# A change to a kernel

A Trainium2 kernel in Tile. Each change is traced through the code before it is run; then its result is given, and at the end why.

## The inputs

From the reference program:

~~~python
D_MODEL = 1024
BATCH = 1
SEQ = 512
DEPTH = 2
GRID_W = 64
CTX_LEN = 256
GLA_HEADS = 4
GLA_DK = 48
GLA_DV = 96
GLA_RANK = 16
GLA_TAU = 16.0
GLA_CHUNK = 64
SWA_HEADS = 6
SWA_KV_HEADS = 2
HEAD_DIM = 64
WINDOW = 128
Q_BLOCK = 128
ROPE_BASE = 10000.0
POOL_WINDOWS = (2, 4, 8, 16)
POOL_GROUP = 64
D_FF = 2816
CONV_W = 3
EPS = 1e-6
NEG_INF = -1e30
GLA_QK = GLA_HEADS * GLA_DK
GLA_V = GLA_HEADS * GLA_DV
SWA_Q = SWA_HEADS * HEAD_DIM
SWA_KV = SWA_KV_HEADS * HEAD_DIM
POOL_W = len(POOL_WINDOWS) * POOL_GROUP
MIX_W = GLA_V + SWA_Q + POOL_W
IN_SPLITS = (GLA_QK, GLA_QK, GLA_V, GLA_V, GLA_RANK, GLA_RANK, SWA_Q, SWA_KV, SWA_KV, POOL_W)
IN_W = GLA_QK * 2 + GLA_V * 2 + GLA_RANK * 2 + SWA_Q + SWA_KV * 2 + POOL_W
kernel_name = 'hybrid_gla_swa_pool_prefix_dit'
F32 = jnp.float32
_drawn_inputs = setup_inputs
def setup_inputs(seed: int = 0) -> dict:
    key = jax.random.key(seed)
    ks = jax.random.split(key, 24)
    D = D_MODEL
    nrm = lambda k, shape: jax.random.normal(k, shape, F32)
    return {
        'x': nrm(ks[0], (BATCH, SEQ, D)),
        'c': nrm(ks[1], (BATCH, D)),
        'ctx': nrm(ks[2], (BATCH, CTX_LEN, D)),
        'c_ctx': nrm(ks[3], (D,)),
        'w_ada': nrm(ks[4], (DEPTH, D, 6 * D)) * (0.5 * D ** -0.5),
        'b_ada': nrm(ks[5], (DEPTH, 6 * D)) * 0.02,
        'norm1_g': 1.0 + 0.02 * nrm(ks[6], (DEPTH, D)),
        'w_in': nrm(ks[7], (DEPTH, D, IN_W)) * D ** -0.5,
        'gla_w_dec': nrm(ks[8], (DEPTH, 2, GLA_RANK, GLA_QK)) * GLA_RANK ** -0.5,
        'gla_b_dec': nrm(ks[9], (DEPTH, 2, GLA_QK)) * 0.1,
        'gla_norm_g': 1.0 + 0.02 * nrm(ks[10], (DEPTH, GLA_DV)),
        'q_norm_g': 1.0 + 0.02 * nrm(ks[11], (DEPTH, HEAD_DIM)),
        'k_norm_g': 1.0 + 0.02 * nrm(ks[12], (DEPTH, HEAD_DIM)),
        'sink_logit': nrm(ks[13], (DEPTH, SWA_HEADS)),
        'pool_w': nrm(ks[14], (DEPTH, len(POOL_WINDOWS), POOL_GROUP, POOL_GROUP)) * POOL_GROUP ** -0.5,
        'pool_scale': 1.0 + 0.1 * nrm(ks[15], (DEPTH, POOL_W)),
        'w_out': nrm(ks[16], (DEPTH, MIX_W, D)) * MIX_W ** -0.5,
        'norm2_g': 1.0 + 0.02 * nrm(ks[17], (DEPTH, D)),
        'w_up': nrm(ks[18], (DEPTH, D, 2 * D_FF)) * D ** -0.5,
        'conv_w': nrm(ks[19], (DEPTH, CONV_W, 2 * D_FF)) * CONV_W ** -0.5,
        'conv_b': nrm(ks[20], (DEPTH, 2 * D_FF)) * 0.02,
        'w_down': nrm(ks[21], (DEPTH, D_FF, D)) * D_FF ** -0.5,
    }
def setup_inputs(seed=0):
    import zlib
    import numpy as np
    out = dict(_drawn_inputs(seed))
    spreads = {}
    factors = {'norm1_g': 7.06,
     'gla_b_dec': 7.427,
     'gla_norm_g': 8.0,
     'q_norm_g': 8.0,
     'k_norm_g': 8.0,
     'sink_logit': 8.0,
     'pool_scale': 2.859,
     'norm2_g': 6.532,
     'conv_b': 6.944}
    for name, (base, spread) in spreads.items():
        noise = np.random.default_rng([zlib.crc32(name.encode()), seed]).standard_normal(out[name].shape)
        drawn = base * np.exp(spread * noise) if base else spread * noise
        out[name] = __import__('jax').numpy.asarray(drawn.astype(out[name].dtype))
    for name, factor in factors.items():
        out[name] = (out[name] * factor).astype(out[name].dtype)
    return out
~~~

## The kernel

This version passes the check below. Parts that the changes do not touch are left out, as marked.

~~~python
from contextlib import ExitStack
import concourse.bass as bass
import concourse.tile as tile
from concourse import mybir
from concourse._compat import with_exitstack
F32 = mybir.dt.float32
F32R = mybir.dt.float32r
BF16 = mybir.dt.bfloat16
I32 = mybir.dt.int32
U8 = mybir.dt.uint8
AF = mybir.ActivationFunctionType
ALU = mybir.AluOpType
AX = mybir.AxisListType
D = 1024
KD = 8
# ... lines 16 to 21 left out
HG = 4
DK = 48
DV = 96
GQ, GK, GV, GG, ZF, AQ, AV, PU = 0, 192, 384, 768, 1152, 1184, 1696, 1824
# ... lines 26 to 32 stand in the diff
CTX = slice(513, 769)
def tok(t):
    b = 128 * t if t < 4 else 513 + 128 * (t - 4)
    return slice(b, b + 128)
# ... lines 37 to 40 left out
def trunk_kernel(ctx: ExitStack, tc: tile.TileContext, a, out, dbg=None):
    nc = tc.nc
    V, A, G, T = nc.vector, nc.scalar, nc.gpsimd, nc.tensor
    const = ctx.enter_context(tc.tile_pool(name="const", bufs=1))
    slabs = ctx.enter_context(tc.tile_pool(name="slabs", bufs=NSLAB))
    tiny = ctx.enter_context(tc.tile_pool(name="tiny", bufs=6))
    psum = ctx.enter_context(tc.tile_pool(name="psum", bufs=1, space=bass.MemoryType.PSUM))
    dram = ctx.enter_context(tc.tile_pool(name="dr", bufs=1, space=bass.MemoryType.DRAM))
    def slab(dt=F32, w=SW, name="sl"):
        return slabs.tile([128, w], dt, tag="s", name=name)
    class Ring:
        def __init__(self, pool, n, w, dt, name):
            self.t = [pool.tile([128, w], dt, name=f"{name}{i}") for i in range(n)]
            self.i = -1
# ... lines 55 to 61 stand in the diff
    tk2 = Ring(const, 2, 384, F32, "tk2")
    tdg = Ring(const, 2, 128, F32, "tdg")
    bb = Ring(psum, 2, 1024, F32, "bb")
    scp = psum.tile([128, 1024], F32, name="scp")
    msc = [psum.tile([128, 512], F32, name=f"msc{i}") for i in range(2)]
    bb3 = [bb.t[0], bb.t[1], scp]
# ... lines 68 to 72 left out
        if dbg is not None and name in dbg:
            nc.sync.dma_start(out=dbg[name], in_=ap)
    ident = const.tile([128, 128], F32, name="ident")
    nc.sync.dma_start(out=ident, in_=a["k_ident"])
    ones = const.tile([128, 128], F32, name="ones")
    V.memset(ones, 1.0)
    identb = const.tile([128, 128], BF16, name="identb")
    V.tensor_copy(identb, ident)
    bandb = const.tile([128, 2, 128], BF16, name="bandb")
    band32 = tkr()[:, 0:256]
    G.dma_start(out=band32, in_=a["k_band"])
    V.tensor_copy(bandb.rearrange("p a b -> p (a b)"), band32)
    tri = const.tile([128, 1024], U8, name="tri")
    tri32 = tkr()
    G.dma_start(out=tri32, in_=a["k_tri"])
    for i in range(2):
        V.tensor_copy(tri[:, 512 * i:512 * i + 512], tri32)
    scanm = const.tile([128, 512], F32, name="scanm")
    G.dma_start(out=scanm, in_=a["k_scan"])
    rope_c = const.tile([128, 4, 64], F32, name="rope_c")
    G.dma_start(out=rope_c, in_=a["k_cos"].rearrange("(t p) d -> p t d", p=128))
    rope_s = const.tile([128, 4, 64], F32, name="rope_s")
    G.dma_start(out=rope_s, in_=a["k_sin"].rearrange("(t p) d -> p t d", p=128))
    zbuf = [const.tile([128, 1024], F32, name=f"zbuf{i}") for i in range(1)]
# ... lines 97 to 109 left out
    xdram = dram.tile([KD, 128, XW], F32, name="xdram")
# ... lines 111 to 115 left out
        V.tensor_scalar(t.bitcast(I32), v.bitcast(I32), 1, None, op0=ALU.logical_shift_right)
        V.tensor_scalar(y.bitcast(I32), t.bitcast(I32), -1, 0x5F3759DF, op0=ALU.mult, op1=ALU.add)
        V.tensor_scalar(h, v, -0.5, None, op0=ALU.mult)
        for _ in range(3):
# ... lines 120 to 125 left out
        V.tensor_scalar(v, ss, inv_n, EPS, op0=ALU.mult, op1=ALU.add)
        return newton(v)
    nosync = mybir.DependencyInfo(mybir.DependencyClass.NoSync, mybir.DependencyReason.DATA)
    def after(inst, prev):
        def raw(x):
            return getattr(x, "ins", x)
        tc.add_manual_dep(raw(inst), raw(prev).name, nosync, reason="buffer order")
        return inst
    def transpose(out_ap, in_ap):
        T.transpose(out_ap, in_ap, ident)
    steps = []
    def step(fn, job=None):
        steps.append((job, fn))
# ... lines 139 to 154 left out
    def split(src, n=1024):
        hi, lo = whi(), wlo()
# ... lines 157 to 159 left out
    def wjob(*parts, n=1024):
        def load():
            st = wst()
            for view, src in parts:
                nc.sync.dma_start(out=view(st), in_=src)
            return split(st, n)
        return load
# ... lines 167 to 173 left out
    def kview(nk, n):
        return lambda st: st[:, 0:nk * n].rearrange("p (k n) -> p k n", k=nk)
    def rows(w, r0, nk, c0, n):
        return w[r0:r0 + 128 * nk, c0:c0 + n].rearrange("(k p) n -> p k n", p=128)
    def pairjob(w, half, c0, c1):
        if c1 == c0 + 128:
            return wjob((kview(4, 256), rows(w, 512 * half, 4, c0, 256)))
        return wjob(
            (lambda st: kview(4, 256)(st)[:, :, 0:128], rows(w, 512 * half, 4, c0, 128)),
            (lambda st: kview(4, 256)(st)[:, :, 128:256], rows(w, 512 * half, 4, c1, 128)),
        )
# ... lines 185 to 188 left out
    LATG = (slice(0, 512), LAT)
# ... lines 190 to 192 left out
    def ada_prep():
# ... lines 194 to 199 left out
        pt = msc[0][:, 0:128]
# ... lines 201 to 204 left out
    def ada_steps(l, q0, q1, ps):
        res = []
        bank = ps
        ps = ps[:, 0:256]
        def mk(kt):
            def fn(st):
                busy.add(id(bank)) if kt < KD - 1 else busy.discard(id(bank))
                for i in range(4):
                    T.matmul(ps[32 * i:32 * i + 32, :], cT[:, kt, :], st[:, 256 * i:256 * i + 256],
                             start=kt == 0, stop=kt == KD - 1, tile_position=(0, 32 * i))
                if kt == KD - 1:
                    sb = tkr()[:, 0:256]
                    V.tensor_copy(sb, ps)
                    for b in range(2):
                        transpose(ps[:, 128 * b:128 * b + 128], sb[:, 128 * b:128 * b + 128])
                    pv = ps.rearrange("p (b i s) -> p s i b", b=2, i=4)
                    for h, q in enumerate((q0, q1)):
                        for s in range(2):
                            V.tensor_tensor(modT[l][:, s, q:q + 4].rearrange("p (i b) -> p i b", b=2),
                                            pv[:, s, 2 * h:2 * h + 2],
                                            vecT[l][:, q:q + 4].rearrange("p (i b) -> p i b", b=2), op=ALU.add)
                        v, k0 = q // 8, q % 8
                        if v in (1, 4):
                            n = v // 3
                            g = vecT[l][:, 48 + 8 * n + k0:52 + 8 * n + k0]
                            for s in range(2):
                                V.scalar_tensor_tensor(amod[l][:, s, n, k0:k0 + 4], in0=modT[l][:, s, q:q + 4],
                                                       scalar=1.0, in1=g, op0=ALU.add, op1=ALU.mult)
            return fn
        for kt in range(KD):
            w = a["w_ada"][l, 128 * kt:128 * kt + 128]
            if q1 == q0 + 4:
                job = rawjob((lambda st: st, w[:, 128 * q0:128 * q0 + 1024]))
            else:
                job = rawjob((lambda st: st[:, 0:512], w[:, 128 * q0:128 * q0 + 512]),
                             (lambda st: st[:, 512:1024], w[:, 128 * q1:128 * q1 + 512]))
            res.append((job, mk(kt)))
        return res
    filler, filler1 = [], []
    def tick(n=1, f=filler):
        for _ in range(n):
            if f:
                job, fn = f.pop(0)
                step(fn, job)
    def load_vectors(l):
        st, s2 = tkr(), tkr()
        G.dma_start(out=st[0:NV, 0:128], in_=a["k_vecs"][l])
        G.dma_start(out=s2[0:66, 0:128], in_=a["k_cw"][l, 0:66])
        G.dma_start(out=s2[0:66, 128:256], in_=a["k_cw"][l, 66:132])
        pt = msc[1]
# ... lines 255 to 261 left out
        G.dma_start(out=wd, in_=a["k_wd"][l])
        G.dma_start(out=pw, in_=a["k_pw"][l])
        G.dma_start(out=gqk, in_=a["k_gqk"][l:l + 1, :].partition_broadcast(128))
        G.dma_start(out=sink, in_=a["sink_logit"][l:l + 1, :].partition_broadcast(128))
        V.tensor_scalar(nsink, sink, -1.0, None, op0=ALU.mult)
    def make_h(l, n, xs, rs, table, with_ctx=True):
# ... lines 268 to 276 left out
        for k in range(KD):
            t = slab(name="ht")
            hi = slab(F32R, name="hhi")
            lo = slab(F32R, name="hlo")
# ... lines 281 to 296 left out
    def acc_stats(acc, nt):
        pt = msc[1]
# ... lines 299 to 314 left out
    def load_x():
# ... lines 316 to 319 left out
        for t in range(6):
# ... lines 321 to 323 left out
            pt = bb3[t % 3]
# ... lines 325 to 330 left out
            V.tensor_tensor(ss[:, t:t + 1], h[:, 0:1], h[:, 1:2], op=ALU.add)
            for k in range(KD):
                (V.tensor_copy if k % 4 else A.copy)(xs[k][:, tok(t)], pt[:, 128 * k:128 * k + 128])
        st0["ss"] = ss
        st0["xs"] = xs
    def layer(l):
# ... lines 337 to 341 left out
        w_in = a["w_in"][l]
        def norm1():
# ... lines 344 to 346 left out
            for k in range(KD):
                G.dma_start(out=xdram[k], in_=st0["xs"][k][:, 0:XW])
            st0["xs"] = None
        step(norm1)
        def tm_chunk(key, ci, widths):
            def fn(hi, lo):
                ps = s[key] = bb3
                hh, hl = s["h"]
                order = [(k, t) for k in range(2) for t in toks] if ci < 3 else [(k, t) for t in toks for k in range(2)]
                for k, t in order:
# ... lines 357 to 360 left out
                    T.matmul(o, hh[kk][:, tok(t)], hi[:, 512 * k + c0:512 * k + c1], start=st, stop=False)
                    T.matmul(o, hh[kk][:, tok(t)], lo[:, 512 * k + c0:512 * k + c1], start=False, stop=False)
                    T.matmul(o, hl[kk][:, tok(t)], hi[:, 512 * k + c0:512 * k + c1], start=False, stop=sp)
            return fn
# ... lines 365 to 371 stand in the diff
            if last:
                V.memset(ssq[:, 32:48], 1.0)
            for t in toks:
                c0 = 0 if (full or t < 4) else 384
                pv = s["g1"][t // 2][:, 512 * (t % 2) + c0:512 * (t % 2) + 512]
                raw = slab(name="raw")
                A.copy(raw[:, c0:512], pv)
                sq = slab(name="qsq")
                A.activation(sq[:, c0:512], pv, func=AF.Square)
                V.tensor_reduce(ssq[:, 8 * t + c0 // 64:8 * t + 8],
                                sq[:, c0:512].rearrange("p (h d) -> p h d", d=64), axis=AX.X, op=ALU.add)
# ... lines 383 to 385 left out
            s["KT"] = [slab(F32R, name="KT") for _ in range(4)]
        step(prep_a)
        def prep_b(t):
            def fn():
                h0 = 0 if (full or t < 4) else 6
                raw = s["raw"].pop(t)
# ... lines 392 to 395 left out
                V.tensor_tensor(r3, r3, rsb, op=ALU.mult)
                G.tensor_tensor(raw[:, c0:512], raw[:, c0:512], gqk[:, c0:512], op=ALU.mult)
                y = raw
                if t < 4:
# ... lines 400 to 402 left out
                    G.tensor_tensor(m[:, 0:512].rearrange("p (h d) -> p h d", d=64), r3, sb, op=ALU.mult)
                    V.tensor_tensor(r3, r3, cb, op=ALU.mult)
                    m4 = m[:, 0:512].rearrange("p (b f i) -> p b f i", f=2, i=16)
                    r4 = raw[:, 0:512].rearrange("p (b f i) -> p b f i", f=2, i=16)
                    V.tensor_tensor(r4, r4, m4[:, :, ::-1, :], op=ALU.add)
                if h0 == 0:
# ... lines 409 to 411 left out
                    A.copy(q4[:, :, 0, :], yq)
                    V.tensor_tensor(q4[:, :, 1, :], yq, q4[:, :, 0, :].bitcast(F32), op=ALU.subtract)
                    QT = slab(F32R, name="QT")
                    for h0, nq in ((0, 4), (4, 2)):
                        pt = msc[0]
                        for h in range(nq):
                            transpose(pt[:, 128 * h:128 * h + 128],
                                      qs[:, 128 * (h0 + h):128 * (h0 + h) + 128].bitcast(F32))
                        A.copy(QT[:, 128 * h0:128 * (h0 + nq)], pt[:, 0:128 * nq])
# ... lines 421 to 424 left out
                for f in range(2):
                    A.copy(k4[:, :, f, :], yk)
                for f in range(2):
                    V.tensor_tensor(k4[:, :, 2 + f, :], yk, k4[:, :, f, :].bitcast(F32), op=ALU.subtract)
                pt = msc[0]
                for i in range(4):
                    transpose(pt[:, 128 * i:128 * i + 128], ks[:, 128 * i:128 * i + 128].bitcast(F32))
                for i in range(4):
                    (A.copy if i % 2 else V.tensor_copy)(s["KT"][i][:, 128 * t:128 * t + 128],
                                                         pt[:, 128 * i:128 * i + 128])
            return fn
        for ci in range(4):
# ... lines 437 to 452 stand in the diff
            if i not in s["mix"]:
                s["mix"][i] = slab(name="mix")
            return s["mix"][i]
        def att_loc(t):
            return list(range(max(0, t - 1), min(3, t + 1) + 1)) if t < 4 else []
        def att_score(t, j, g):
            def fn():
# ... lines 460 to 471 left out
                if loc:
                    o = scp[:, base:512]
                    r = slice(128 * loc[0], 128 * loc[0] + wl)
                    T.matmul(o, q, k0[:, r], start=True, stop=False)
                    nm = [(0, 0)] * (loc[0] < t) + [(len(loc) - 1, 1)] * (loc[-1] > t)
                    T.matmul(o, q, k1[:, r], start=False, stop=not nm)
                    for i, (b, side) in enumerate(nm):
                        T.matmul(scp[:, base + 128 * b:base + 128 * b + 128], identb, bandb[:, side, :],
                                 start=False, stop=i == len(nm) - 1)
                o = scp[:, 512:768]
                T.matmul(o, q, k0[:, 512:768], start=True, stop=False)
                T.matmul(o, q, k1[:, 512:768], start=False, stop=True)
                mx = tiny.tile([128, 1], F32, tag="mx", name="mx")
                V.tensor_reduce(mx, scp[:, base:768], axis=AX.X, op=ALU.max)
                V.tensor_scalar(negm[:, g:g + 1], mx, -0.125, nsink[:, h:h + 1], op0=ALU.mult, op1=ALU.min)
                p = slab(name="P")
                A.activation(p[:, 0:wl + 256], scp[:, base:768], func=AF.Exp, bias=negm[:, g:g + 1], scale=0.125,
                             accum_out=ls[:, g:g + 1])
                st["P"].append(p)
            return fn
        def att_value(t, j):
            def fn():
                st = s.pop(("att", t, j))
# ... lines 495 to 498 left out
                V.tensor_tensor(es, negm, sink[:, j:6:3], op=ALU.add)
                A.activation(es, es, func=AF.Exp)
                V.tensor_tensor(ls, ls, es, op=ALU.add)
# ... lines 502 to 504 left out
                for g in range(2):
                    V.tensor_scalar(P[g][:, 0:w], P[g][:, 0:w], rl[:, g:g + 1], None, op0=ALU.mult)
                    p = slab(name="PT")
                    for b0 in range(0, len(keys), 4):
                        pt = msc[0] if id(msc[1]) in busy else msc[g]
                        nb = min(4, len(keys) - b0)
                        for i in range(nb):
                            transpose(pt[:, 128 * i:128 * i + 128], P[g][:, 128 * (b0 + i):128 * (b0 + i) + 128])
                        (A.copy if g == 0 else V.tensor_copy)(p[:, 128 * b0:128 * (b0 + nb)], pt[:, 0:128 * nb])
                    PT.append(p)
# ... lines 515 to 521 stand in the diff
                    s["QT"].pop(t)
            return fn
        def fm_chunk(key, half, gr, done, ring=bb):
            def fn(hi, lo):
                if half == 0:
                    s[key] = [ring() for _ in range(2)]
                hh, hl = s["h"]
                order = [(k, m) for k in range(4) for m in range(2)] if half == 0 else \
                    [(k, m) for m in range(2) for k in range(4)]
                for k, m in order:
                    kk = 4 * half + k
                    c = 256 * k + 128 * m
                    acc3(s[key][m], hi[:, c:c + 128], lo[:, c:c + 128], hh[kk], hl[kk], gr,
                         kk == 0, kk == KD - 1)
                    if kk == KD - 1:
                        done(m, s[key][m])
            return fn
        both = (LATG, CTXPG)
        qg = both if full else (LATG,)
        kqw = XW
        qw = XW if full else 512
        def kq_job(half, c0, zcol):
            def load():
                st = wst()
                v = st[:, 0:896].rearrange("p (k n) -> p k n", k=4)
                nc.sync.dma_start(out=v[:, :, 0:192], in_=rows(w_in, 512 * half, 4, c0, 192))
                if zcol is not None:
                    nc.sync.dma_start(out=v[:, :, 192:224], in_=rows(w_in, 512 * half, 4, zcol, 32))
                hi, lo = whi(), wlo()
# ... lines 551 to 553 left out
                ih = A.copy(blk(hi, 0, 4, 0, 48), src)
                il = V.tensor_tensor(blk(lo, 0, 4, 0, 48), src, blk(hi, 0, 4, 0, 48).bitcast(F32), op=ALU.subtract)
                for x, i in ((hi, ih), (lo, il)):
                    after(G.memset(blk(x, 2 if zcol is not None else 0, 4, 48, 64).bitcast(F32), 0.0), i)
# ... lines 558 to 570 left out
        back = []
        for half in range(2):
            back.append((kq_job(half, GK, ZF), fm_chunk("kk", half, both, keep("k", kqw))))
        for half in range(2):
            back.append((kq_job(half, GQ, None), fm_chunk("qq", half, qg, keep("q", qw))))
        s["sg"] = {}
        def gate(i):
            def fn(m, ps):
                e = slab(name="sge")
                t = slab(name="sg")
                A.activation(e[:, 0:qw], ps[:, 0:qw], func=AF.Exp, scale=-1.0)
                G.tensor_scalar(e[:, 0:qw], e[:, 0:qw], 1.0, None, op0=ALU.add)
                V.reciprocal(e[:, 0:qw], e[:, 0:qw])
                V.scalar_tensor_tensor(t[:, 0:qw], in0=ps[:, 0:qw], scalar=vecT[l][:, 114 + i[m]:115 + i[m]],
                                       in1=e[:, 0:qw], op0=ALU.mult, op1=ALU.mult)
                s["sg"][i[m]] = t
            return fn
        s["pu"] = {}
        def keep_pu(i, ps):
            t = slab(name="pu")
            nseg = ((0, 8), (520, 528), (784, 792)) if full else ((0, 8), (520, 528))
            ic = A.copy(t[:, 8:520], ps[:, 0:512])
            for b0, b1 in nseg:
                after(G.memset(t[:, b0:b1], 0.0), ic)
            if full:
                A.copy(t[:, 528:784], ps[:, 513:769])
            s["pu"][i] = t
            s["pu_i"] = ic
        def pool_branch(i):
            def fn():
                n = 792 if full else 528
                u = s["pu"][i]
                inv = slab(name="inv")
                after(G.dma_start(out=inv[:, 0:n], in_=a["k_inv"][i][:, 0:n]), s["pu_i"])
                cur = u
                lv = 1
                tiles = {}
                lo_, hi_ = 0, n
# ... lines 609 to 632 stand in the diff
                    T.matmul(ps[:, 512:768], pw[:, i, :], m[:, 528:784], start=True, stop=True)
                    rr.append((slice(512, 768), CTX))
                mx_ = mix_tile(6 + i)
                sc = vecT[l][:, 108 + i:109 + i]
                for p, x in rr:
# ... lines 638 to 661 stand in the diff
            if i < len(pairs):
# ... lines 663 to 683 stand in the diff
                t2 = slab(name="la2")
                A.activation(t1[:, 0:XW], z[:, 0:XW], func=AF.Abs, bias=bcol)
                A.activation(t1[:, 0:XW], t1[:, 0:XW], func=AF.Exp, scale=-1.0)
                A.activation(t1[:, 0:XW], t1[:, 0:XW], func=AF.Ln, bias=1.0)
                V.tensor_scalar(t2[:, 0:XW], z[:, 0:XW], bcol, 0.0, op0=ALU.add, op1=ALU.min)
                G.tensor_tensor(t2[:, 0:XW], t2[:, 0:XW], t1[:, 0:XW], op=ALU.subtract)
                B = t1
                for x, n in ((LAT, 512), (CTX, 256)):
                    if d == 0:
                        V.tensor_tensor_scan(B[:, x], scanm[:, 0:n], t2[:, x], 0.0, op0=ALU.mult, op1=ALU.add)
                    else:
                        V.tensor_tensor_scan(B[:, x][:, ::-1], scanm[:, 0:n], t2[:, x][:, ::-1], 0.0,
                                             op0=ALU.mult, op1=ALU.add)
                s["B"][d, pr] = B
            return fn
        s["dk"] = {}
        s["KE"] = {}
        s["ke"] = {}
        def kend(d, pr):
            def fn():
                B = s["B"][d, pr]
                e0 = 63 if d == 0 else 0
                dk = tiny.tile([128, 12], F32, tag=f"dk{d}{pr}", name="dk", bufs=1)
                A.activation(dk[:, 0:8], B[:, e0:512:64], func=AF.Exp, scale=1.0 / 16)
                A.activation(dk[:, 8:12], B[:, 513 + e0:769:64], func=AF.Exp, scale=1.0 / 16)
                s["dk"][d, pr] = dk
                t = slab(name="ke")
                for x, n in ((LAT, 8), (CTX, 4)):
                    b3 = B[:, x].rearrange("p (c i) -> p c i", i=64)
                    V.tensor_tensor(t[:, x].rearrange("p (c i) -> p c i", i=64),
                                    b3[:, :, e0:e0 + 1].to_broadcast([128, n, 64]), b3, op=ALU.subtract)
                    A.activation(t[:, x], t[:, x], func=AF.Exp, scale=1.0 / 16)
# ... lines 716 to 731 stand in the diff
            def fn():
                n = 4 if part == 0 else 8
                off = 8 if part == 0 else 0
                if part == 0 and i == 0:
                    for d in range(2):
# ... lines 737 to 744 stand in the diff
                    t, r = c // 2, c % 2
# ... lines 746 to 754 stand in the diff
                            if part == 0 and j < n:
                                cc = j if d == 0 else n - 1 - j
                                return s["SC"][d][:, 384 * pr + 96 * cc:384 * pr + 96 * cc + 96]
                            j = 0 if part == 0 else j
                            cc = j if d == 0 else 7 - j
                            return s["SL"][d, pr][:, 96 * cc:96 * cc + 96]
                        if part == 0 and i == 0:
                            V.tensor_copy(slot(1), upd)
                        else:
                            V.scalar_tensor_tensor(slot(i + 1), in0=slot(i), scalar=s["dk"][d, pr][:, c:c + 1],
                                                   in1=upd, op0=ALU.mult, op1=ALU.add)
            return fn
        s["qd"], s["ki"] = {}, {}
        def qdec(d, pr):
            def fn():
                B = s["B"].pop((d, pr))
                ki = slab(name="ki")
                qd = slab(name="qd")
                regs = (LAT, CTX) if full else (LAT,)
                for x in regs:
                    A.activation(ki[:, x], B[:, x], func=AF.Exp, scale=-1.0 / 16)
                    G.tensor_tensor(ki[:, x], ki[:, x], s["k"][pr][:, x], op=ALU.mult)
                    A.activation(qd[:, x], B[:, x], func=AF.Exp, scale=1.0 / 16)
                    iq = V.scalar_tensor_tensor(qd[:, x], in0=s["q"][pr][:, x], scalar=DK ** -0.5, in1=qd[:, x],
                                           op0=ALU.mult, op1=ALU.mult)
                s["qd"][d, pr] = qd
                s["ki"][d, pr] = ki
                s["qd_i"] = iq
            return fn
        def gla_score(t):
            def fn():
                for par in range(2):
                    for d in range(2):
                        for pr in range(2):
                            c = 512 * par + 256 * d + 128 * pr
                            T.matmul(scp[:, c:c + 128], s["ki"][d, pr][64 * par:64 * par + 64, tok(t)],
                                     s["qd"][d, pr][64 * par:64 * par + 64, tok(t)], start=True, stop=True)
                z = zbuf[0]
                V.copy_predicated(z, tri, scp)
                sm = tkr()
                z3 = z.rearrange("p (a d n) -> p a d n", a=2, d=2)
                V.tensor_tensor(sm.rearrange("p (a n) -> p a n", a=2), z3[:, :, 0, :], z3[:, :, 1, :], op=ALU.add)
                s["sm", t] = sm
            return fn
        def gla_out(t):
            def fn():
                sm = s.pop(("sm", t))
                raw, sq = tk2(), tk2()
                ss = tiny.tile([128, 4], F32, tag="gss", name="gss")
                for par in range(2):
                    o = msc[par]
                    for pr in range(2):
# ... lines 807 to 813 stand in the diff
                            for d in range(2):
                                if t < 4:
                                    S_ = s["SL"][d, pr][:, 96 * c:96 * c + 96]
                                else:
# ... lines 818 to 821 left out
                                todo.append((r, d, c, S_))
                        for i, (r, d, c, S_) in enumerate(todo):
                            T.matmul(o[64 * r:64 * r + 64, oc:oc + 96],
# ... lines 825 to 832 left out
                V.tensor_reduce(ss, sq.rearrange("p (h v) -> p h v", v=96), axis=AX.X, op=ALU.add)
                rs = rstd(ss, 1.0 / DV)
                r3 = raw.rearrange("p (h v) -> p h v", v=96)
                V.tensor_tensor(r3, r3, rs.unsqueeze(2).to_broadcast([128, 4, 96]), op=ALU.mult)
                pt = msc[0]
                for i in range(3):
                    transpose(pt[:, 128 * i:128 * i + 128], raw[:, 128 * i:128 * i + 128])
                for i in range(3):
# ... lines 841 to 852 stand in the diff
                gu.append(gla_score(gt[i]))
            if i > 0:
                gu.append(gla_out(gt[i - 1]))
        w_out = a["w_out"][l]
        def outjob(part, c0):
            if part == 0:
                return wjob(
                    (lambda st: kview(4, 256)(st)[0:64, 0:3, :],
                     w_out[384:576, c0:c0 + 256].rearrange("(k p) n -> p k n", p=64)),
                    (lambda st: kview(4, 256)(st)[64:128, 0:3, :],
                     w_out[576:768, c0:c0 + 256].rearrange("(k p) n -> p k n", p=64)),
                    (lambda st: kview(4, 256)(st)[:, 3, :], w_out[768:896, c0:c0 + 256]),
                )
            return wjob((lambda st: kview(4, 256)(st)[:, 0, :], w_out[896:1024, c0:c0 + 256]),
                        (lambda st: kview(4, 256)(st)[:, 1:4, :], rows(w_out, 0, 3, c0, 256)))
        kmap = ((3, 4, 5, 6), (7, 0, 1, 2))
        og = (LATG, CTXG) if full else (LATG,)
        regs = [(0, slice(0, 512), LAT)] + ([(1, slice(512, 768), CTX)] if full else [])
        xregs = [LAT, CTX] if full else [LAT]
        def reload():
            xs = []
# ... lines 874 to 880 stand in the diff
        def residual(m, ps, gi):
            x = s["xs"][m]
            for g, p, r in regs:
                V.scalar_tensor_tensor(x[:, r], in0=ps[:, p], scalar=modT[l][:, g, 8 * gi + m:8 * gi + m + 1],
                                       in1=x[:, r], op0=ALU.mult, op1=ALU.add)
        def mix_split(kk):
            w = XW if full else 512
            f = s["mix"].pop(kk)
            hi, lo = slab(F32R, name="mixh"), slab(F32R, name="mixl")
            for x in xregs:
                A.copy(hi[:, x], f[:, x])
                V.tensor_tensor(lo[:, x], f[:, x], hi[:, x].bitcast(F32), op=ALU.subtract)
            s["mixh"][kk], s["mixl"][kk] = hi, lo
        s["mixh"], s["mixl"] = {}, {}
        def out_chunk(mp, part):
            def fn(hi, lo):
                if mp == 0:
                    for kk in kmap[part]:
                        mix_split(kk)
                pss = [bb() for _ in range(2)]
                for m in range(2):
                    for i, kk in enumerate(kmap[part]):
                        c = 256 * i + 128 * m
                        acc3(pss[m], hi[:, c:c + 128], lo[:, c:c + 128], s["mixh"][kk], s["mixl"][kk], og,
                             i == 0, i == 3)
                    residual(2 * mp + m, pss[m], 2)
# ... lines 907 to 918 stand in the diff
            rs = rstd(ss, 1.0 / D)
            s["mixh"] = s["mixl"] = None
            s["h"] = make_h(l, 1, s["xs"], rs, "silu_and_others", with_ctx=full)
            s["act"] = {}
# ... lines 923 to 925 left out
        step(norm2)
# ... lines 927 to 929 left out
        def conv(m_tile, ps):
# ... lines 931 to 935 left out
            if full:
                for (p, x), w in zip(((slice(0, W - 1), slice(1, W)), (slice(1, W), slice(0, W - 1))), (w0, w2)):
                    V.scalar_tensor_tensor(t[:, x], in0=ps[:, p], scalar=w, in1=t[:, x], op0=ALU.mult, op1=ALU.add)
            else:
                for (p, x), w in zip(rr, (w0, w2)):
                    V.scalar_tensor_tensor(t[:, x], in0=ps[:, p], scalar=w, in1=t[:, x], op0=ALU.mult, op1=ALU.add)
            return t
        def up_done(j):
            def fn(m, ps):
# ... lines 945 to 947 left out
                ta, tg = s.pop("ta"), conv(KF + j, ps)
                A.activation(tg[:, 0:W], tg[:, 0:W], func=AF.Silu)
                G.tensor_tensor(ta[:, 0:W], ta[:, 0:W], tg[:, 0:W], op=ALU.mult)
                hi = slab(F32R, name="ahi")
                lo = slab(F32R, name="alo")
                A.copy(hi[:, 0:W], ta[:, 0:W])
                V.tensor_tensor(lo[:, 0:W], ta[:, 0:W], hi[:, 0:W].bitcast(F32), op=ALU.subtract)
# ... lines 955 to 978 left out
        def out_rows(m):
            x = s["xs"][m]
            pt = msc[m % 2]
# ... lines 982 to 987 left out
        def down(j0, nk, final):
            for mp in range(4):
                step(down_chunk(j0, nk, mp, final), wjob((kview(nk, 256), rows(w_down, 128 * j0, nk, 256 * mp, 256)), n=256 * nk))
                tick(1, filler1)
# ... lines 992 to 994 left out
        for gi, nk in enumerate(FF_GROUPS):
# ... lines 996 to 999 left out
            if gi == len(FF_GROUPS) - 1:
# ... lines 1001 to 1004 left out
                step(alloc_acc)
            down(j0, nk, gi == len(FF_GROUPS) - 1)
            j0 += nk
        if not last:
            def next_stats():
                for k in range(KD):
                    G.memset(s["xs"][k][:, 512:770:257], 0.0)
# ... lines 1012 to 1016 left out
            step(next_stats)
    step(ada_prep)
    step(lambda: load_vectors(0))
    step(load_x)
    for hf in range(2):
# ... lines 1022 to 1029 stand in the diff
        layer(l)
    run_steps()
_INS = ["x", "c", "ctx", "c_ctx", "w_ada", "w_in", "sink_logit", "w_out", "w_up", "w_down"]
def _layout(inputs):
# ... lines 1034 to 1064 left out
    same = (i[:, None] // 64) == (i[None, :] // 64)
# ... lines 1066 to 1074 left out
    inv = np.power(f(10000.0), -np.arange(nf, dtype=f) / f(nf)).astype(f)
# ... lines 1076 to 1101 left out
~~~

## The check

Each version is built for the chip and then run in the instruction-level simulator with its race detector on. The run must end, and the outputs must be finite and agree with the reference within bounds. A version can fail by a data race, a semaphore race, a deadlock, NaN or inf, wrong values, a read of memory that it has not written, or a refusal by the build. The simulator fills memory that was never written with NaN and refuses most reads of bytes that still belong to an earlier tile. Tile gives a tile its slot at its first write; tiles of one tag take their slots in the order in which the code first writes them, while other ready work may be reordered; a deadlock over slots is found when the kernel is built.

## Change 1, to the kernel above

~~~diff
--- before.py
+++ after.py
@@ -26,7 +26,8 @@
 NV = 117
 XW = 770
 SW = 792
-NSLAB = 43
+NSLAB = 42
+ATT_SHARE = 0.5
 FF_GROUPS = (4, 4, 4, 4, 4, 2)
 LAT = slice(0, 512)
 CTXP = slice(512, 770)
@@ -55,7 +56,7 @@
         def __call__(self):
             self.i = (self.i + 1) % len(self.t)
             return self.t[self.i]
-    wst = Ring(const, 3, 1024, F32, "wst")
+    wst = Ring(const, 4, 1024, F32, "wst")
     whi = Ring(const, 3, 1024, F32R, "whi")
     wlo = Ring(const, 3, 1024, F32R, "wlo")
     tkr = Ring(const, 2, 512, F32, "tk")
@@ -365,7 +366,7 @@
         for ci in range(4):
             job = wjob((kview(2, 512), rows(w_in, 256 * ci, 2, AQ, 512)))
             step(tm_chunk("g1", ci, lambda t: (0, 512) if (full or t < 4) else (384, 512)), job)
-            tick(3)
+            tick(1)
         def prep_a():
             s["raw"] = {}
             ssq = tiny.tile([128, 48], F32, tag="ssq", name="ssq")
@@ -437,16 +438,21 @@
             job = wjob((lambda st: kview(2, 512)(st)[:, :, 0:128], rows(w_in, 256 * ci, 2, AV, 128)),
                        (lambda st: kview(2, 512)(st)[:, :, 128:512], rows(w_in, 256 * ci, 2, GV, 384)))
             step(tm_chunk("g2", ci, lambda t: (0, 512)), job)
-            tick(3)
+            tick(1)
             if ci == 0:
                 for t in range(6):
                     step(prep_b(t))
         def evac_v():
-            s["V"] = []
+            s["av"] = slab(name="av")
+            s["gv"] = [slab(name="gv") for _ in range(3)]
             for t in range(6):
-                v = slab(name="v")
-                (A.copy if t % 2 else V.tensor_copy)(v[:, 0:512], s["g2"][t // 2][:, 512 * (t % 2):512 * (t % 2) + 512])
-                s["V"].append(v)
+                p = s["g2"][t // 2][:, 512 * (t % 2):512 * (t % 2) + 512]
+                e0, e1 = (A.copy, V.tensor_copy) if t % 2 else (V.tensor_copy, A.copy)
+                e0(s["av"][:, 128 * t:128 * t + 128], p[:, 0:128])
+                e1(s["gv"][t // 2][:, 384 * (t % 2):384 * (t % 2) + 384], p[:, 128:512])
+        def gv(t, h):
+            c = 384 * (t % 2) + 96 * h
+            return s["gv"][t // 2][:, c:c + 96]
         step(evac_v)
         s["mix"] = {}
         def mix_tile(i):
@@ -515,7 +521,7 @@
                 o = msc[0][:, 0:128]
                 for i, kt_ in enumerate(keys):
                     for g in range(2):
-                        T.matmul(o[64 * g:64 * g + 64, :], s["V"][kt_][:, 64 * g:64 * g + 64],
+                        T.matmul(o[64 * g:64 * g + 64, :], s["av"][:, 128 * kt_ + 64 * g:128 * kt_ + 64 * g + 64],
                                  PT[g][:, 128 * i:128 * i + 128], start=i == 0, stop=i == len(keys) - 1)
                 A.copy(mix_tile(3 + j)[:, tok(t)], o)
                 if j == 2:
@@ -609,24 +615,19 @@
                 w_top, w_bot = (2, 4) if i == 0 else (8, 16)
                 x2 = slab(name="x2")
                 G.tensor_tensor(x2[:, 1:n], u[:, 0:n - 1], u[:, 1:n], op=ALU.add)
+                x4 = slab(name="x4")
                 if i == 0:
-                    x4 = slab(name="x4")
                     G.tensor_tensor(x4[64:128, 2:n - 1], x2[64:128, 1:n - 2], x2[64:128, 3:n], op=ALU.add)
-                    top, bot = x2, x4
                 else:
-                    x4 = slab(name="x4")
                     G.tensor_tensor(x4[:, 2:n - 1], x2[:, 1:n - 2], x2[:, 3:n], op=ALU.add)
-                    x8 = slab(name="x8")
-                    G.tensor_tensor(x8[:, 4:n - 3], x4[:, 2:n - 5], x4[:, 6:n - 1], op=ALU.add)
-                    x16 = slab(name="x16")
-                    G.tensor_tensor(x16[64:128, 8:n - 7], x8[64:128, 4:n - 11], x8[64:128, 12:n - 3], op=ALU.add)
-                    top, bot = x8, x16
-                m = slab(name="pm")
+                    G.tensor_tensor(x2[:, 4:n - 3], x4[:, 2:n - 5], x4[:, 6:n - 1], op=ALU.add)
+                    G.tensor_tensor(x4[64:128, 8:n - 7], x2[64:128, 4:n - 11], x2[64:128, 12:n - 3], op=ALU.add)
+                m = x2
                 r = slice(8, n - 8)
-                G.tensor_tensor(m[0:64, r], top[0:64, r], inv[0:64, r], op=ALU.mult)
-                G.tensor_tensor(m[64:128, r], bot[64:128, r], inv[64:128, r], op=ALU.mult)
+                G.tensor_tensor(m[0:64, r], x2[0:64, r], inv[0:64, r], op=ALU.mult)
+                G.tensor_tensor(m[64:128, r], x4[64:128, r], inv[64:128, r], op=ALU.mult)
                 G.tensor_tensor(m[:, r], m[:, r], u[:, r], op=ALU.subtract)
-                ps = scp
+                ps = bb()
                 T.matmul(ps[:, 0:512], pw[:, i, :], m[:, 8:520], start=True, stop=True)
                 rr = [(slice(0, 512), LAT)]
                 if full:
@@ -638,24 +639,22 @@
                     A.activation(mx_[:, x], ps[:, p], func=AF.Copy, scale=sc)
                 s["pu"].pop(i)
             return fn
-        def last_pair(m, ps):
-            if m == 0:
-                gate([2, 2])(0, ps)
-            else:
-                keep_pu(0, ps)
+        def keep_pu2(m, ps):
+            keep_pu(m, ps)
+        for half in range(2):
+            back.append((pairjob(w_in, half, PU, PU + 128), fm_chunk("f2", half, qg, keep_pu2)))
+        n_pool = len(back)
         for half in range(2):
             back.append((pairjob(w_in, half, GG, GG + 128), fm_chunk("f1", half, qg, gate([0, 1]))))
-        for half in range(2):
-            back.append((pairjob(w_in, half, GG + 256, PU), fm_chunk("f2", half, qg, last_pair)))
-        def pu1(hi, lo):
+        def gg2(hi, lo):
             ps = bb()
             hh, hl = s["h"]
             for k in range(KD):
                 acc3(ps, hi[:, 128 * k:128 * k + 128], lo[:, 128 * k:128 * k + 128], hh[k], hl[k], qg,
                      k == 0, k == KD - 1)
-            keep_pu(1, ps)
+            gate([2])(0, ps)
             s["h"] = None
-        back.append((wjob((kview(8, 128), rows(w_in, 0, 8, PU + 128, 128))), pu1))
+        back.append((wjob((kview(8, 128), rows(w_in, 0, 8, GG + 256, 128))), gg2))
         pairs = [(t, j) for t in ((4, 5, 0, 1, 2, 3) if full else range(4)) for j in range(3)]
         units = []
         for i in range(len(pairs) + 1):
@@ -663,21 +662,24 @@
                 units += [att_score(*pairs[i], g) for g in range(2)]
             if i > 0:
                 units.append(att_value(*pairs[i - 1]))
+        s["units"] = units
         done_u = 0
         for i, (job, fn) in enumerate(back):
-            upto = (i + 1) * len(units) // len(back)
+            upto = (i + 1) * int(len(units) * ATT_SHARE) // len(back)
             for u in units[done_u:upto]:
                 step(u)
             done_u = upto
             step(fn, job)
             tick(2)
-        for i in range(2):
-            step(pool_branch(i))
+            if i + 1 == n_pool:
+                for i2 in range(2):
+                    step(pool_branch(i2))
+        units = units[done_u:]
         s["B"] = {}
         def decay(d, pr):
             def fn():
                 bcol = vecT[l][:, 110 + 2 * d + pr:111 + 2 * d + pr]
-                z = scp
+                z = bb()
                 for o, m in both:
                     T.matmul(z[:, o], wd[:, 2 * d + pr, :], s["k"][0][:, m], start=True, stop=True)
                 t1 = slab(name="la1")
@@ -716,16 +718,15 @@
                     G.tensor_tensor(t[:, x], t[:, x], s["k"][pr][:, x], op=ALU.mult)
                 s["ke"][d, pr] = t
             return fn
-        def kend_T(t):
+        def kend_T(d, pr):
             def fn():
-                pt = msc[t % 2]
-                for i, (d, pr) in enumerate(((0, 0), (0, 1), (1, 0), (1, 1))):
-                    transpose(pt[:, 128 * i:128 * i + 128], s["ke"][d, pr][:, tok(t)])
+                pt = bb()
+                ke = s["ke"].pop((d, pr))
+                for t in range(6):
+                    transpose(pt[:, 128 * t:128 * t + 128], ke[:, tok(t)])
                 e = slab(name="KE")
-                A.copy(e[:, 0:512], pt)
-                s["KE"][t] = e
-                if len(s["KE"]) == 6:
-                    s["ke"] = None
+                A.copy(e[:, 0:768], pt[:, 0:768])
+                s["KE"][d, pr] = e
             return fn
         s["SL"], s["SC"] = {}, {}
         def state(part, i):
@@ -737,8 +738,9 @@
                         s["SC"][d] = slab(name="SC")
                         for pr in range(2):
                             s["SL"][d, pr] = slab(name="SL")
+                bk = bb()
                 for d in range(2):
-                    ps = msc[d]
+                    ps = bk[:, 512 * d:512 * d + 512]
                     c = off + (i if d == 0 else n - 1 - i)
                     if part == 1 and i == n - 1:
                         continue
@@ -746,9 +748,8 @@
                     for pr in range(2):
                         for hh in range(2):
                             T.matmul(ps[64 * hh:64 * hh + 64, 96 * pr:96 * pr + 96],
-                                     s["KE"][t][64 * r:64 * r + 64, 256 * d + 128 * pr + 64 * hh:256 * d + 128 * pr + 64 * hh + 64],
-                                     s["V"][t][64 * r:64 * r + 64, 128 + 96 * (2 * pr + hh):128 + 96 * (2 * pr + hh) + 96],
-                                     start=True, stop=True)
+                                     s["KE"][d, pr][64 * r:64 * r + 64, 128 * t + 64 * hh:128 * t + 64 * hh + 64],
+                                     gv(t, 2 * pr + hh)[64 * r:64 * r + 64, :], start=True, stop=True)
                     for pr in range(2):
                         upd = ps[:, 96 * pr:96 * pr + 96]
                         def slot(j):
@@ -807,7 +808,7 @@
                         h = 2 * pr + par
                         oc = 96 * pr
                         T.matmul(o[:, oc:oc + 96], sm[:, 256 * par + 128 * pr:256 * par + 128 * pr + 128],
-                                 s["V"][t][:, 128 + 96 * h:128 + 96 * h + 96], start=True, stop=False)
+                                 gv(t, h), start=True, stop=False)
                         todo = []
                         for r in range(2):
                             c = 2 * t + r
@@ -841,12 +842,18 @@
                     V.tensor_tensor(mix_tile(i)[:, tok(t)], pt[:, 128 * i:128 * i + 128], s["sg"][i][:, tok(t)],
                                     op=ALU.mult)
             return fn
-        gu = [decay(d, pr) for d in range(2) for pr in range(2)]
-        gu += [kend(d, pr) for d in range(2) for pr in range(2)]
-        gu += [kend_T(t) for t in range(6)]
-        gu += [qdec(d, pr) for d in range(2) for pr in range(2)]
-        gu += [state(0, i) for i in range(4)]
-        gu += [state(1, i) for i in range(7)]
+        g1u = []
+        for d in range(2):
+            for pr in range(2):
+                g1u += [decay(d, pr), kend(d, pr), kend_T(d, pr)]
+        g1u += [state(0, i) for i in range(4)]
+        g1u += [state(1, i) for i in range(7)]
+        for i in range(max(len(g1u), len(units))):
+            for lst in (units, g1u):
+                n0, n1 = i * len(lst) // max(len(g1u), len(units)), (i + 1) * len(lst) // max(len(g1u), len(units))
+                for u in lst[n0:n1]:
+                    step(u)
+        gu = [qdec(d, pr) for d in range(2) for pr in range(2)]
         gt = (4, 5, 0, 1, 2, 3) if full else (0, 1, 2, 3)
         for i in range(len(gt) + 1):
             if i < len(gt):
@@ -874,7 +881,7 @@
             w = XW if full else 512
             for k in range(KD):
                 x = slab(name=f"x{k}")
-                after(G.dma_start(out=x[:, 0:w], in_=xdram[k][:, 0:w]), s["qd_i"])
+                G.dma_start(out=x[:, 0:w], in_=xdram[k][:, 0:w])
                 xs.append(x)
             s["xs"] = xs
             s["acc"] = slab(name="acc")
@@ -907,12 +914,19 @@
                     if part == 1:
                         square_acc(s["acc"], s["xs"][2 * mp + m], mp == 0 and m == 0, xregs)
             return fn
-        for u in gu:
+        for u in gu[:4]:
             step(u)
         step(reload)
-        for part in range(2):
-            for mp in range(4):
-                step(out_chunk(mp, part), outjob(part, 256 * mp))
+        gu = gu[4:]
+        done_u = 0
+        for mp in range(4):
+            upto = (mp + 1) * len(gu) // 4
+            for u in gu[done_u:upto]:
+                step(u)
+            done_u = upto
+            step(out_chunk(mp, 0), outjob(0, 256 * mp))
+        for mp in range(4):
+            step(out_chunk(mp, 1), outjob(1, 256 * mp))
         def norm2():
             nt = 6 if full else 4
             ss = acc_stats(s["acc"], nt)
@@ -1022,8 +1036,9 @@
         for job, fn in ada_steps(0, 4 * hf, 8 + 4 * hf, msc[0]):
             step(fn, job)
     step(lambda: load_vectors(1))
-    for v in (2, 3, 4, 5):
+    for v in (2, 3, 4):
         filler.extend(ada_steps(0, 8 * v, 8 * v + 4, msc[1]))
+    filler1.extend(ada_steps(0, 40, 44, msc[1]))
     for v in range(6):
         filler1.extend(ada_steps(1, 8 * v, 8 * v + 4, msc[v % 2]))
     for l in range(DEPTH):
~~~

### Trace

1. Hunks, in order.
- `NSLAB` 43 to 42 (tag "s"); new `ATT_SHARE = 0.5`.
- Ring `wst` 3 to 4 tiles.
- `tick(3)` to `tick(1)` in the g1 and g2 loops.
- `evac_v`: six `v` slabs become `av` plus three `gv`; helper `gv(t, h)`.
- `att_value` reads `s["av"]`.
- `pool_branch`: `x8`, `x16`, `pm` folded into `x2`, `x4`; PSUM `scp` to `bb()`.
- `back` reordered: pu pair, gates, `gg2`; pool steps move inside the loop; half of the attention units are deferred.
- `decay`, `kend_T`, `state` use `bb()`; `KE` keyed by (d, pr).
- `g1u` interleaved with the remaining units; `qdec` after `state`.
- `reload` loses `after(..., s["qd_i"])`; `out_chunk(mp, 0)` interleaved with gla units.
- `ada_steps(0, 40, 44)` moves to the head of `filler1`.

2. Space. One slab less frees 792·4 = 3168 B per partition, one `wst` adds 4096 B: net +928 B. Pool lines are left out, so the total cannot be formed.

3. `av` and `gv` indices. `av` spans 6·128 = 768 ≤ 792 columns; `gv[t//2]` spans 768. Old read `128 + 96h` of `V[t]` maps to `p[:, 128:512]` column 96h, which is `gv(t, h)`. For t=5, h=3: c = 384+288 = 672, end 768. Both copies read one bank from two engines; Tile serializes such a pair. Indices agree.

4. `pool_branch`, i=1, n=792. `x4[2:791]` comes from `x2[1:792]`. Then `x2[4:789]` is overwritten from `x4[2:787]`, `x4[6:791]`; `x4[64:128, 8:785]` comes from `x2[4:781]`, `x2[12:789]`, all holding x8 values. `m[0:64, 8:784]` is in place; `m[64:128]` is written from `x4`. No instruction has a shifted overlap of input and output. Values match the old code. `pairjob(PU, PU+128)` gives m=0,1 to `keep_pu(m)`; `n_pool` = 2+2+2 = 6, so the pool steps follow the second half that fills `s["pu"]`.

5. The `bb` ring. `fm_chunk` holds both tiles across two halves; only attention units (`scp`, `msc`) and fillers sit between the halves. The pool steps come after i=5, a closed pair. `kend_T` writes 768 fp32 columns, six transposes of 128, none crossing a bank. `KE[d,pr][64r.., 128t+64hh]` equals the old block `256d+128pr+64hh` of `KE[t]`. In `state`, d selects bank 0 or 1 of `bk`; d=0 and d=1 use opposite r but different banks. All are read within their step.

6. Filler counts. `filler` now holds 3·8 = 24 steps. Layer 0 ticks: 4 + 4 + 9·2 = 26 ≥ 24, so v=2,3,4 finish inside `back`, before `residual(..., 2)`. With `tick(1)` the v=2 group takes eight ticks and is open on `msc[1]` through both loops. `prep_b` uses `msc[0]`, and `att_value` has `msc[0] if id(msc[1]) in busy`. In `back`, v=3 covers i=0..3 and v=4 covers i=4..7; no other printed user of `msc[1]` falls there.

7. v=5 in `filler1`. It is needed by `residual(..., 5)` in `down_chunk`. The printed tick is `tick(1, filler1)` after each `down_chunk`, four per group. Unless eight ticks precede the first down group, `modT[0][:, g, 40+m]` is read unwritten. Lines 992 to 994 and 996 to 999, with the up loop, are left out; the number of ticks there cannot be counted. `filler1` grows from 48 to 56 steps, against 24 printed ticks in `down` per layer, so the hidden lines must already tick. Open.

8. Interleave. Layer 0: 18 pairs, 54 units; `int(27)`, three per `back` step, 27 remain; `g1u` has 12+4+7 = 23. Layer 1: 36 units, 18 remain. Score/value order is preserved. GLA steps avoid `scp` and `msc` until `gla_score`, which follows all units. `tri` masking into `zbuf` is unchanged.

9. Slab count in the late `back` phase, layer 0. Live: h 16, KT 4, QT up to 6, av+gv 4, k 2, q 2, mix 3..5 is 3: about 37 with QT partly released (27 units cover three t's, so about 4 QT: 35). Add P pairs 2 to 4, PT 2, pu 2, inv, x2, x4, mix 6: close to 42. Lines of `keep` are left out, so the count is not exact. `reload` is not yet in play in code order.

10. The removed edge. `reload` issues eight `G.dma_start(out=x, in_=xdram[k])`. Their only data dependency is the write of `xdram` in `norm1`, at the layer start. The `after(..., s["qd_i"])` edge held them back until the last `qdec`. Does anything else hold them? Tiles of one tag are first written in code order, and `x{k}` carry tag "s" like `ki` and `qd`. The `x` loads therefore cannot take slots before the last `qd` first write. That ordering closes the early-grab suspicion. The other `after` calls in the kernel concern second writes or similar ordering, and do not change that rule.

11. Slab count at `reload`, layer 0. After `state` and `qdec`: SC 2, SL 4, qd 4, ki 4, sg 3, gv 3, mix 3..7 is 5: 25. B, KE, k, q, av, KT, QT are released once their readers finish, all earlier in code. `reload` adds 8 + acc = 34. `gla_out` adds mix 0..2: 37. `gu` after the cut has 12 units; for mp=0 `upto` = 3: score(4), score(5), out(4), so the three mix tiles are allocated: 37. Then `out_chunk(0,0)` runs `mix_split` on 3,4,5,6: each takes two slabs and frees one. kk=3: 39, then 38; kk=4: 40, 39; kk=5: 41, 40; kk=6: 42, 41. Peak 42 = `NSLAB`, exactly fitting. The release of each f needs only its own copy and subtract. Does `acc` count? `s["acc"] = slab(name="acc")` has its first write in `square_acc` at part 1 unless the following hidden line writes it; without it the peak is 41.

12. First-write order of `acc`. If `acc` is first written in part 1, slots come at first write, which only eases step 11. Later gla units use `tkr`, `tk2`, `zbuf`, `tiny`, no slabs (newton's temporaries are left out). At `out_chunk(0,1)` the GLA slabs are free: x 8, mixh/l 8, acc, mix 4, plus 8 splits.

13. Slab count in the g1u phase. h is freed after `gg2`. Live: KT 4, QT 3, av/gv 4, k,q 4, sg 3, mix 5 = 23, P/PT up to 6, B 4, KE 4, transient la2/ke: 39. At `state(0,0)` SC, SL add 6: 23+6+8+6 = 43 at worst, but SL's first write comes at `slot(4)`, i=3, and by then QT has fallen to about 1 or 2: 41 to 42. Tight.

14. Mix values. `out_chunk(mp,0)` uses mix 3..6, complete after the units and pool steps; residual onto `xs` uses `bb`, not touched by gla units. Layer 1 reads only LAT columns with w=512.

15. Weighing. No printed line gives a certain fault. Possible ones: a slot deadlock at the tight peaks of steps 9, 11, 13, and an unwritten `modT` read in step 7, resting on unseen lines. The riskiest new access is the unguarded `reload` DMA, closed by the shared `tag="s"` order. A pass is forecast, with deadlock the next likeliest.

Verdict before the run: it passes the check (chance of passing: 57 in 100).

### Result

The version passed the check.

## Why change 1 passed

A near version deadlocked:

~~~text
DeadlockException: Deadlock detected!
Tile pm_1790 (needed by I-1791, InstTensorTensor from kernel.py::632) is waiting for a slot of tag 's' of pool 'slabs' (bufs=42); all of that tag's slots are held by KT_777, KT_778, KT_779, KT_780, P_1676, P_1709, QT_835, QT_866, QT_897, QT_928, av_1150, gv_1151, gv_1152, gv_1153, hhi_456, hhi_468, hhi_479, hhi_490, hhi_501, hhi_512, hhi_523, hhi_534, hlo_457, hlo_469, hlo_480, hlo_491, hlo_502, hlo_513, hlo_524, hlo_535, inv_1784, kq_1320, kq_1346, kq_1526, kq_1552, mix_1284, mix_1389, mix_1490, pu_1736, pu_1766, x2_1786, x4_1788.
If the tiles on a line above must be live at the same time, raise bufs= for their tag or give some of them another tag.
[cut]
~~~

From that version to this one:

~~~diff
--- before.py
+++ after.py
@@ -616,20 +616,15 @@
                 x2 = slab(name="x2")
                 G.tensor_tensor(x2[:, 1:n], u[:, 0:n - 1], u[:, 1:n], op=ALU.add)
+                x4 = slab(name="x4")
                 if i == 0:
-                    x4 = slab(name="x4")
                     G.tensor_tensor(x4[64:128, 2:n - 1], x2[64:128, 1:n - 2], x2[64:128, 3:n], op=ALU.add)
-                    top, bot = x2, x4
                 else:
-                    x4 = slab(name="x4")
                     G.tensor_tensor(x4[:, 2:n - 1], x2[:, 1:n - 2], x2[:, 3:n], op=ALU.add)
-                    x8 = slab(name="x8")
-                    G.tensor_tensor(x8[:, 4:n - 3], x4[:, 2:n - 5], x4[:, 6:n - 1], op=ALU.add)
-                    x16 = slab(name="x16")
-                    G.tensor_tensor(x16[64:128, 8:n - 7], x8[64:128, 4:n - 11], x8[64:128, 12:n - 3], op=ALU.add)
-                    top, bot = x8, x16
-                m = slab(name="pm")
+                    G.tensor_tensor(x2[:, 4:n - 3], x4[:, 2:n - 5], x4[:, 6:n - 1], op=ALU.add)
+                    G.tensor_tensor(x4[64:128, 8:n - 7], x2[64:128, 4:n - 11], x2[64:128, 12:n - 3], op=ALU.add)
+                m = x2
                 r = slice(8, n - 8)
-                G.tensor_tensor(m[0:64, r], top[0:64, r], inv[0:64, r], op=ALU.mult)
-                G.tensor_tensor(m[64:128, r], bot[64:128, r], inv[64:128, r], op=ALU.mult)
+                G.tensor_tensor(m[0:64, r], x2[0:64, r], inv[0:64, r], op=ALU.mult)
+                G.tensor_tensor(m[64:128, r], x4[64:128, r], inv[64:128, r], op=ALU.mult)
                 G.tensor_tensor(m[:, r], m[:, r], u[:, r], op=ALU.subtract)
                 ps = bb()
~~~

The deciding place is the pool branch. It now runs inside the `back` loop at `if i + 1 == n_pool`, while the 16 `h` slabs are live, and `NSLAB` has dropped to 42. The rule comes from the check statement and the message: a tile needs a free slot of its tag at its first write, and tiles of one tag are first written in code order.

The near version's message lists the holders when `pm` asks for a slot. They are hhi/hlo 16, KT 4, QT 4, av 1, gv 3, kq 4, mix 3, P 2, pu 2, inv, x2 and x4, 42 in all. With no `x8` or `x16` listed, this is branch i=0, and `pm` would be the 43rd. The build finds this, so no program results.

In this version `m = x2` removes that slab. `mix_tile(6 + i)` is first written after the matmul on `m`, when `inv` and `x4` have no readers left. At i=1, mix 6 replaces the popped `pu[0]` and x8/x16 fold into `x2` and `x4`, so the peak is again 42. The starting kernel had `pm` too, but ran the pool steps after `pu1` set `s["h"] = None` and after all attention units. The in-place GpSimd chain passed the simulator; on the chip, not run.

The trace in hindsight. Steps 4 and 9 touched the deciding place but never joined it. Step 4 checked the folding for values only. Step 9 left the peak as "close to 42" on a guessed count; the terms it lists add up to 45 to 47, because it counts PT and mix 6 as live together with `inv` and `x4`. The message gives exactly 42 at the pool step, with P 2, no PT and no mix 6, so `m = x2` is the closing line. Step 9's "27 units cover three t's" is the count at the end of `back`; the pool steps follow 18 units, leaving QT 4, while three finished t's would leave 3, not the step's "about 4". In code order three `P` tiles await their `att_value` after 18 units, and the message lists two. The third is probably released early, since its transposes write PSUM and need no slab. Step 15 named the `reload` DMA as riskiest instead. Step 11's peak of 42 is one too high: no hidden line follows `s["acc"] = slab(name="acc")`, the next line is `def residual`, and `acc` is first used by `square_acc` at part 1, so that peak is 41. Steps 2 and 7 rested on left-out lines, and step 13 on an estimate. The pass settles space, the peaks of steps 11 and 13, and the `modT` read of step 7.

To carry over. When a change moves a step earlier into a phase where long-lived tiles of the same tag are still held, and lowers `bufs`, list the holders at each first write inside the moved step and compare the total with `bufs`. An in-place rewrite in the same diff may be what makes the count fit.
